# A change to a kernel

A Trainium2 kernel in Tile. Each change is traced through the code before it is run; then its result is given, and at the end why.

## The inputs

From the reference program:

~~~python
D_MODEL = 1024
BATCH = 1
SEQ = 256
DEPTH = 2
D_MIX = D_MODEL
GROUP_DIM = 64
W_A = D_MIX // 4
W_SSD = D_MIX // 2
W_CONF = D_MIX - W_A - W_SSD
A_CONV = 3
SSD_HEAD_DIM = 64
SSD_HEADS = W_SSD // SSD_HEAD_DIM
SSD_GROUPS = 2
SSD_STATE = 128
SSD_CONV = 4
SSD_CHUNK = 128
SSD_XBC = W_SSD + 2 * SSD_GROUPS * SSD_STATE
CONF_KERNEL = 31
IN_COLS = 3 * W_A + W_SSD + SSD_XBC + SSD_HEADS + 2 * W_CONF
D_FF = ((8 * D_MODEL // 3 + 127) // 128) * 128
N_EXPERTS = 8
TOP_K = 2
D_FF_EXPERT = 7 * D_MODEL // 2
MOE_BLOCK = 128
N_DENSE = (DEPTH + 1) // 2
N_MOE = DEPTH // 2
EPS = 1e-5
_SPLITS = list(np.cumsum([W_A, W_A, W_A, W_SSD, SSD_XBC, SSD_HEADS])[:])
kernel_name = "hybrid_shortconv_ssd_conformer_moe"
_drawn_inputs = setup_inputs
def setup_inputs(seed: int = 0) -> dict:
    key = jax.random.key(seed)
    ks = jax.random.split(key, 32)
    f32 = jnp.float32
    def nrm(k, shape, scale):
        return jax.random.normal(k, shape, f32) * scale
    def gain(k, shape):
        return 1.0 + 0.02 * jax.random.normal(k, shape, f32)
    dt0 = jnp.exp(jax.random.uniform(ks[5], (DEPTH, SSD_HEADS), f32,
                                     math.log(1e-3), math.log(1e-1)))
    dt_bias = dt0 + jnp.log(-jnp.expm1(-dt0))
    a_log = jnp.log(jax.random.uniform(ks[6], (DEPTH, SSD_HEADS), f32, 1.0, 16.0))
    return {
        'x': jax.random.normal(ks[0], (BATCH, SEQ, D_MODEL), f32),
        'norm_mix': gain(ks[1], (DEPTH, D_MODEL)),
        'w_in': nrm(ks[2], (DEPTH, D_MODEL, IN_COLS), D_MODEL ** -0.5),
        'conv_a_w': nrm(ks[3], (DEPTH, A_CONV, W_A), A_CONV ** -0.5),
        'conv_ssd_w': nrm(ks[4], (DEPTH, SSD_CONV, SSD_XBC), SSD_CONV ** -0.5),
        'conv_ssd_b': nrm(ks[7], (DEPTH, SSD_XBC), 0.02),
        'dt_bias': dt_bias,
        'a_log': a_log,
        'd_skip': 1.0 + 0.1 * jax.random.normal(ks[8], (DEPTH, SSD_HEADS), f32),
        'ssd_norm_w': gain(ks[9], (DEPTH, W_SSD)),
        'conv_conf_w': nrm(ks[10], (DEPTH, CONF_KERNEL, W_CONF), CONF_KERNEL ** -0.5),
        'conv_conf_b': nrm(ks[11], (DEPTH, W_CONF), 0.02),
        'conf_ln_g': gain(ks[12], (DEPTH, W_CONF)),
        'conf_ln_b': nrm(ks[13], (DEPTH, W_CONF), 0.02),
        'w_out': nrm(ks[14], (DEPTH, D_MIX, D_MODEL), D_MIX ** -0.5),
        'norm_ffn': gain(ks[15], (DEPTH, D_MODEL)),
        'ffn_w_gate': nrm(ks[16], (N_DENSE, D_MODEL, D_FF), D_MODEL ** -0.5),
        'ffn_w_up': nrm(ks[17], (N_DENSE, D_MODEL, D_FF), D_MODEL ** -0.5),
        'ffn_w_down': nrm(ks[18], (N_DENSE, D_FF, D_MODEL), D_FF ** -0.5),
        'moe_router': nrm(ks[19], (N_MOE, D_MODEL, N_EXPERTS), D_MODEL ** -0.5),
        'moe_w_gate': nrm(ks[20], (N_MOE, N_EXPERTS, D_MODEL, D_FF_EXPERT), D_MODEL ** -0.5),
        'moe_w_up': nrm(ks[21], (N_MOE, N_EXPERTS, D_MODEL, D_FF_EXPERT), D_MODEL ** -0.5),
        'moe_w_down': nrm(ks[22], (N_MOE, N_EXPERTS, D_FF_EXPERT, D_MODEL), D_FF_EXPERT ** -0.5),
        'norm_final': gain(ks[23], (D_MODEL,)),
    }
def setup_inputs(seed=0):
    import zlib
    import numpy as np
    out = dict(_drawn_inputs(seed))
    spreads = {}
    factors = {'conf_ln_g': 15.69,
     'conf_ln_b': 7.622,
     'norm_final': 24.463,
     'ssd_norm_w': 3.727,
     'norm_ffn': 5.764}
    for name, (base, spread) in spreads.items():
        noise = np.random.default_rng([zlib.crc32(name.encode()), seed]).standard_normal(out[name].shape)
        drawn = base * np.exp(spread * noise) if base else spread * noise
        out[name] = __import__('jax').numpy.asarray(drawn.astype(out[name].dtype))
    for name, factor in factors.items():
        out[name] = (out[name] * factor).astype(out[name].dtype)
    return out
~~~

## The kernel

This version passes the check below. Parts that the changes do not touch are left out, as marked.

~~~python
from contextlib import ExitStack
import concourse.bass as bass
import concourse.tile as tile
from concourse import mybir
from concourse.bass import ds
from concourse._compat import with_exitstack
F32 = mybir.dt.float32
F32R = mybir.dt.float32r
I32 = mybir.dt.int32
AF = mybir.ActivationFunctionType
OP = mybir.AluOpType
AX = mybir.AxisListType
P = 128
T = 256
D = 1024
KD = D // P
DFF = 2816
E = 8
DFE = 3584
EPS = 1e-5
BIG = 1000.0
RING_A = 3
RING_B = 3
SPLIT = 4
TAP_OFF = -2000
MANUAL = {mybir.EngineType.SP}
@with_exitstack
def hybrid_decoder(
    ctx: ExitStack, tc: tile.TileContext,
    x, norm_mix, w_in, conv_a_w, conv_ssd_w, conv_ssd_b, dt_bias, a_log, d_skip,
    ssd_norm_w, conv_conf_w, conv_conf_b, conf_ln_g, conf_ln_b, w_out, norm_ffn,
    ffn_w_gate, ffn_w_up, ffn_w_down, moe_router, moe_w_gate, moe_w_up, moe_w_down,
    norm_final, out,
):
    nc = tc.nc
    ACT, DVE, PE, POOL = nc.scalar, nc.vector, nc.tensor, nc.gpsimd
    const = ctx.enter_context(tc.tile_pool(name="const", bufs=1))
    ring_a = ctx.enter_context(tc.tile_pool(name="ring_a", bufs=RING_A))
    split = ctx.enter_context(tc.tile_pool(name="split", bufs=SPLIT))
    big = ctx.enter_context(tc.tile_pool(name="big", bufs=1))
    psum = ctx.enter_context(tc.tile_pool(name="psum", bufs=1, space=bass.MemoryType.PSUM))
    t1 = ExitStack()
    work = t1.enter_context(tc.tile_pool(name="work", bufs=1))
    ctx.enter_context(tc.manual_schedule(engines=MANUAL))
    NB = {"A": 4, "B": 2, "C": 2}
    def bank(tag):
        return psum.tile([P, 512], F32, tag=tag, name=f"ps{tag}", bufs=NB[tag])
    units = []
    def cols_unit(w, c0, n):
        units.append(dict(src=w[:, c0:c0 + n].rearrange("(k p) n -> p k n", p=P), k=KD, n=n, kind="col"))
    def rows_unit(w, r0, kt, c0=0, n=D, kind="row"):
        units.append(dict(src=w[r0:r0 + kt * P, c0:c0 + n].rearrange("(k p) n -> p k n", p=P),
                          k=kt, n=n, kind=kind))
    WIN = [(2312, 512), (1792, 512), (1280, 512), (768, 512), (256, 512), (0, 256)]
    FCH = [(0, 2)] + [(f, 4) for f in range(2, DFF // P, 4)]
    def mixer_units(i):
        for c0, n in WIN:
            cols_unit(w_in[i], c0, n)
        for h in range(2):
            rows_unit(w_out[i], 512 * h, 4, kind="raw")
    mixer_units(0)
    U_FFN = len(units)
    FU = {}
    def gu_unit(f0):
        units.append(dict(src=[ffn_w_gate[0][:, f0 * P:f0 * P + 256].rearrange("(k p) n -> p k n", p=P),
                               ffn_w_up[0][:, f0 * P:f0 * P + 256].rearrange("(k p) n -> p k n", p=P)],
                          k=KD, n=512, kind="gu"))
    for c, (f0, nf) in enumerate(FCH):
        for f in range(0, nf, 2):
            FU["gu", c, f] = len(units)
            gu_unit(f0 + f)
        if c:
            FU["dn", c - 1] = len(units)
            rows_unit(ffn_w_down[0], FCH[c - 1][0] * P, FCH[c - 1][1])
    FU["dn", len(FCH) - 1] = len(units)
    rows_unit(ffn_w_down[0], FCH[-1][0] * P, FCH[-1][1])
    U_MIX1 = len(units)
    mixer_units(1)
    N_T1 = len(units)
    MU = {}
    KCH = DFE // 512
    for k in range(E * KCH):
        e, c = divmod(k, KCH)
        for nm, w in (("g", moe_w_gate), ("u", moe_w_up)):
            MU[nm, k] = len(units)
            rows_unit(w[0, e], 0, KD, c * 512, 512, kind="mov")
        for kk in ([k - 1] if k else []) + ([k] if k == E * KCH - 1 else []):
            MU["d", kk] = len(units)
            rows_unit(moe_w_down[0, kk // KCH], (kk % KCH) * 512, 4, kind="mov")
    NU = len(units)
    pieces = []
    for u, d in enumerate(units):
        if d["kind"] == "col":
            sl = [(slice(0, d["k"]), slice(j * P, (j + 1) * P)) for j in range(d["n"] // P)]
        elif d["kind"] == "gu":
            sl = [(slice(0, d["k"]), slice((a * 2 + f) * P, (a * 2 + f + 1) * P)) for f in range(2) for a in range(2)]
        elif d["kind"] == "raw":
            sl = []
        elif d["kind"] == "row":
            w = min(D, 1024 // d["k"])
            sl = [(slice(0, d["k"]), slice(j * w, (j + 1) * w)) for j in range(d["n"] // w)]
        else:
            w = 1024 // d["n"]
            sl = [(slice(j * w, (j + 1) * w), slice(0, d["n"])) for j in range(d["k"] // w)]
        d["p0"] = len(pieces)
        d["np"] = len(sl)
        pieces += [(u, a, b) for a, b in sl]
    FINE = {0, NU - 2, NU - 1}
    class Stream:
        def __init__(self):
            self.loaded = 0
            self.made = 0
            self.limit = RING_A
            self.freed = 0
            self.ring_b = None
            self.b_open = 0
            self.hl = {}
            self.raw = {}
        def place(self, u):
            if self.ring_b is None or u < self.b_open:
                return ring_a, "raw_a"
            r = (u - self.b_open) % (RING_A + RING_B)
            return (self.ring_b, "raw_b") if r < RING_B else (ring_a, "raw_a")
        def load_upto(self, n):
            n = min(n, NU)
            while self.loaded < n:
# ... lines 127 to 129 left out
                t = pool.tile([P, d["k"], d["n"]], F32, tag=tag, name="raw")
# ... lines 131 to 140 left out
        def open_b(self, pool):
            self.ring_b = pool
            self.b_open = self.loaded
            self.limit = RING_A + RING_B
            self.load_upto(self.freed + self.limit)
        def direct(self, u):
            self.load_upto(u + 1)
            return self.raw[u]
        def done(self, u):
            self.raw.pop(u)
            while self.freed < self.loaded and self.freed not in self.raw:
                self.freed += 1
            self.load_upto(self.freed + self.limit)
        def make_upto(self, n):
            n = min(n, len(pieces))
            while self.made < n:
# ... lines 157 to 163 left out
                hi = split.tile(shp, F32R, tag="hi", name="whi")
                lo = split.tile(shp, F32R, tag="lo", name="wlo")
# ... lines 166 to 169 left out
                if p + 1 == units[u]["p0"] + units[u]["np"]:
                    self.done(u)
        def get(self, u, j):
            p = units[u]["p0"] + j
            self.make_upto(p + SPLIT)
            assert self.made > p
            self.hl.pop(p - SPLIT, None)
            return self.hl[p]
    ws = Stream()
    ident = const.tile([P, P], F32, name="ident")
    mask3 = const.tile([P, 3, P], F32, name="mask3")
    upper = mask3[:, 0]
    strict = const.tile([P, P], F32, name="strict")
    ones = const.tile([P, P], F32, name="ones")
    iota_c = const.tile([P, P], F32, name="iota_c")
    before = const.tile([P, E, E], F32, name="before")
    jp = work.tile([P, P], F32, name="jp")
    POOL.iota(jp, pattern=[[1, P]], base=0, channel_multiplier=-1, allow_small_or_imprecise_dtypes=True)
    DVE.tensor_scalar(ident, jp, 0.0, None, op0=OP.is_equal)
    DVE.memset(ones, 1.0)
    xT = big.tile([P, KD, T], F32, tag="x0", name="xT")
    x_tok = big.tile([P, 2, D], F32, tag="x1", name="x_tok")
    nmix0 = work.tile([8, P], F32, name="nmix0")
# ... lines 193 to 197 left out
    POOL.iota(before, pattern=[[1, E], [-1, E]], base=0, channel_multiplier=0, allow_small_or_imprecise_dtypes=True)
    prow = [work.tile([P, P], F32, name=f"prow{i}") for i in range(2)]
    prow2 = work.tile([12, P], F32, name="prow2")
    COL = {}
    wdt = work.tile([P, 2, KD, 8], F32, name="wdt")
    dtb = work.tile([P, 2, 8], F32, name="dtb")
    alg = work.tile([P, 2, 8], F32, name="alg")
    dsk = work.tile([P, 2, 4], F32, name="dsk")
    wr = const.tile([P, KD, E], F32, name="wr")
    def bcast(ap, dims):
        return bass.AP(tensor=ap.tensor, offset=ap.offset, ap=[[0, P]] + dims)
    def prow_load(i):
        r = 0
        for nm, ap, n in (("conf", conv_conf_w[i].rearrange("k c -> (k c)"), 62),
                          ("conv_ssd", conv_ssd_w[i].rearrange("k c -> (k c)"), 32),
                          ("ssd_b", conv_ssd_b[i], 8), ("norm_mix", norm_mix[i], 8), ("norm_ffn", norm_ffn[i], 8),
                          ("conv_a", conv_a_w[i].rearrange("k c -> (k c)"), 6),
                          ("conf_b", conv_conf_b[i], 2), ("ln_g", conf_ln_g[i], 2)):
            (nc.gpsimd if i else nc.scalar).dma_start(prow[i][r:r + n], ap.rearrange("(r c) -> r c", c=P))
            COL[nm] = r
            r += n
# ... lines 219 to 231 left out
    pc = [work.tile([P, P], F32, name=f"pc{i}") for i in range(2)]
    pc2 = work.tile([P, 12], F32, name="pc2")
    pcn = work.tile([P, 8], F32, name="pcn")
    def col(i, nm, j):
        if nm == "ln_b":
            return pc2[:, 2 * i + j:2 * i + j + 1]
        if nm == "ssd_norm":
            return pc2[:, 4 + 4 * i + j:5 + 4 * i + j]
        if nm == "norm_mix" and i == 0:
            return pcn[:, j:j + 1]
        return pc[i][:, COL[nm] + j:COL[nm] + j + 1]
    def tp(dst, src, n=P):
        PE.matmul(dst, lhsT=src, rhs=ident[:n, :n], start=True, stop=True, is_transpose=True)
# ... lines 245 to 257 left out
    DVE.tensor_scalar(strict, jp, 0.0, None, op0=OP.is_gt)
    DVE.tensor_scalar(before, before, 0.0, None, op0=OP.is_gt)
    def load_cols(i):
        ps = bank("C")
        tp(ps[:, 0:P], prow[i])
        DVE.tensor_copy(pc[i], ps[:, 0:P])
        DVE.tensor_tensor(wdt[:, i], wdt[:, i],
                          pc[i][:, COL["norm_mix"]:COL["norm_mix"] + 8, None].to_broadcast([P, KD, 8]), op=OP.mult)
    def load_rest():
        ps = bank("C")
        PE.matmul(ps[:, 0:12], lhsT=prow2, rhs=ident[:12, :12], start=True, stop=True, is_transpose=True)
        DVE.tensor_copy(pc2, ps[:, 0:12])
        load_cols(1)
        DVE.tensor_tensor(wr, wr, pc[1][:, COL["norm_ffn"]:COL["norm_ffn"] + 8, None].to_broadcast([P, KD, E]),
                          op=OP.mult)
    small = [work]
    def sm(n, name, dt=F32):
        return small[0].tile([P, n], dt, tag=name, name=name, bufs=1)
    def rsqrt(y, v):
        n = v.shape[-1]
        yi = sm(n, f"rs_i{n}", I32)
        a = sm(n, f"rs_a{n}")
        DVE.tensor_scalar(yi, v.bitcast(I32), 1, None, op0=OP.arith_shift_right)
        DVE.tensor_scalar(yi, yi, -1, 0x5f3759df, op0=OP.mult, op1=OP.add)
        y0 = yi.bitcast(F32)
        for it in range(3):
            DVE.scalar_tensor_tensor(a, v, -0.5, y0, op0=OP.mult, op1=OP.mult)
            DVE.tensor_tensor(a, a, y0, op=OP.mult)
            DVE.scalar_tensor_tensor(y, a, 1.5, y0, op0=OP.add, op1=OP.mult)
            y0 = y
    def row_bcast(dst, src_cols):
        for t, c in enumerate(src_cols):
            tp(dst[:, t * P:(t + 1) * P], c.to_broadcast([P, P]))
    def mm3(ps, hi, lo, xh, xl, start, stop):
        kw = dict(skip_group_check=True)
        PE.matmul(ps, lhsT=hi, rhs=xh, start=start, stop=False, **kw)
        PE.matmul(ps, lhsT=hi, rhs=xl, start=False, stop=False, **kw)
        PE.matmul(ps, lhsT=lo, rhs=xh, start=False, stop=stop, **kw)
    def rb2(rb):
        return rb[:, None, :].to_broadcast([P, 2, T])
    def scaled_split(i, nm, j, xh, xl):
        w = col(i, nm, j)
        ACT.activation(xh[:, j], xT[:, j], AF.Copy, scale=w)
        DVE.scalar_tensor_tensor(xl[:, j], xT[:, j], w, xh[:, j].bitcast(F32), op0=OP.mult, op1=OP.subtract)
    def squares():
        sq = big.tile([P, KD, T], F32, tag="x1", name="sq")
        ACT.activation(sq, xT, AF.Square)
        for n in (4, 2, 1):
            DVE.tensor_tensor(sq[:, 0:n], sq[:, 0:n], sq[:, n:2 * n], op=OP.add)
        return sq[:, 0]
    def stage_in():
        return (big.tile([P, KD, T], F32R, tag="x2", name="xh"), big.tile([P, KD, T], F32R, tag="x3", name="xl"))
    def tok_sums(ps, src):
        for t in range(2):
            PE.matmul(ps[:, t:t + 1], lhsT=src[:, t * P:(t + 1) * P], rhs=ones[:, 0:1], start=True, stop=True)
    def rstd_from(ps, n, scale, name):
        v = sm(n, name + "v")
        r = sm(n, name)
        DVE.tensor_scalar(v, ps, scale, EPS, op0=OP.mult, op1=OP.add)
        rsqrt(r, v)
        return r
    def rb_from(r, nt=2, name="rb"):
        ps = bank("C")
        row_bcast(ps, [r[:, t:t + 1] for t in range(nt)])
        rb = work.tile([P, nt * P], F32, tag=name, name=name)
        ACT.copy(rb, ps[:, :nt * P])
        return rb
    def proj_pair(u, j0, xh, xl, n=2):
        ps = bank("B").rearrange("p (a l) -> p a l", a=2)
        for a in range(n):
            hi, lo = ws.get(u, j0 + a)
            for k in range(KD):
                mm3(ps[:, a], hi[:, k], lo[:, k], xh[:, k], xl[:, k],
                    start=(a == 0 and k == 0), stop=(k == KD - 1))
        return ps
    def mixer(i, u0, xh, xl, sqs):
        UG, UBC, UX, UZ, UA, UB, UO1, UO2 = range(u0, u0 + 8)
        own = ExitStack()
        mix = own.enter_context(tc.tile_pool(name="mix", bufs=1, side="right", reuse_waits="tile"))
        def wk(shp, nm, bufs=1, dt=F32):
            return mix.tile(shp, dt, tag=nm, name=nm, bufs=bufs)
        def tmp():
            return work.tile([P, 2, T], F32, tag="tmp", name="tmp", bufs=2)
# ... lines 341 to 348 left out
        def conv4(ps, n, c0):
            xp = xps[n % 2]
            DVE.tensor_tensor(xp[:, :, 3:], ps, rb2(rb), op=OP.mult)
            for a in range(2):
                c = c0 + a
                o = act[:, c]
                ACT.activation(o, xp[:, a, 0:T], AF.Identity, scale=col(i, "conv_ssd", c), bias=col(i, "ssd_b", c))
                for k in range(1, 4):
                    DVE.scalar_tensor_tensor(o, xp[:, a, k:k + T], col(i, "conv_ssd", 8 * k + c), o,
                                             op0=OP.mult, op1=OP.add)
                ACT.activation(o, o, AF.Silu)
# ... lines 360 to 364 left out
        rb = rb_from(r)
        val = tmp()
        DVE.tensor_tensor(val, ps_v, rb2(rb), op=OP.mult)
        gat = tmp()
        DVE.tensor_tensor(gat, ps_g, rb2(rb), op=OP.mult)
# ... lines 370 to 385 left out
        psd = bank("C")
# ... lines 387 to 420 left out
        DVE.tensor_scalar(z, ex, 2.0, None, op0=OP.add)
        DVE.reciprocal(z, z)
        DVE.tensor_tensor(z, z, ex, op=OP.mult)
        z2 = sm(16, "dtz2")
        DVE.tensor_tensor(z2, z, z, op=OP.mult)
# ... lines 426 to 429 left out
        DVE.scalar_tensor_tensor(pl, pl, 1.0, z, op0=OP.add, op1=OP.mult)
        DVE.tensor_scalar(v, v, 0.0, None, op0=OP.max)
        dt = sm(16, "dt")
        DVE.scalar_tensor_tensor(dt, pl, 2.0, v, op0=OP.mult, op1=OP.add)
# ... lines 434 to 467 left out
        def y_pair(c2):
            ps = bank("C").rearrange("p (a l) -> p a l", a=2)
            for a in range(2):
                for h in (4 * c2 + 2 * a, 4 * c2 + 2 * a + 1):
                    q = (h % 2) * 64
                    PE.matmul(ps[q:q + 64, a, :], lhsT=xdt[:, 0, h], rhs=mt[h][:, 0:T],
                              start=True, stop=False, skip_group_check=True)
                    PE.matmul(ps[q:q + 64, a, P:T], lhsT=xdt[:, 1, h], rhs=mt[h][:, T:T + P],
                              start=False, stop=True, skip_group_check=True)
            y2 = ys[:, 2 * c2:2 * c2 + 2]
            for a in range(2):
                c = 2 * c2 + a
                DVE.scalar_tensor_tensor(ys[:, c], act[:, c], dsk[:, i, c:c + 1], ps[:, a], op0=OP.mult, op1=OP.add)
            DVE.tensor_tensor(y2, y2, zs[:, 2 * c2:2 * c2 + 2], op=OP.mult)
            s2 = wk([P, 2, T], "s2")
            ACT.activation(s2, y2, AF.Square)
            DVE.tensor_tensor(sqy[:, c2], s2[:, 0], s2[:, 1], op=OP.add)
        for h in range(4):
            decay(h)
# ... lines 487 to 489 left out
        for h in range(4, 8):
            decay(h)
        DVE.tensor_tensor(ac, psa, rb2(rb), op=OP.mult)
        y_pair(1)
        psu = proj_pair(UA, 2, xh, xl)
        u = tmp()
        DVE.tensor_tensor(u, psu, rb2(rb), op=OP.mult)
        DVE.tensor_tensor(ap_[:, :, 2:], ac, u, op=OP.mult)
        pss = bank("C")
        for g in range(2):
            tok_sums(pss[:, 2 * g:2 * g + 2], sqy[:, g])
        rg = rstd_from(pss[:, 0:4], 4, 1.0 / 256, "rg")
        yf = [big.tile([P, 4, T], F32, tag="yh", name="yf", bufs=2) for _ in range(2)]
        ya = yf[0][:, 0:2]
        for c in range(2):
            DVE.tensor_scalar(ya[:, c], ap_[:, c, 0:T], col(i, "conv_a", c), None, op0=OP.mult)
            for k in range(1, 3):
                DVE.scalar_tensor_tensor(ya[:, c], ap_[:, c, k:k + T], col(i, "conv_a", 2 * k + c), ya[:, c],
                                         op0=OP.mult, op1=OP.add)
        DVE.tensor_tensor(ya, ya, rb2(rb), op=OP.mult)
        psb = proj_pair(UB, 0, xh, xl)
        rgb = rb_from(rg, 4, "rgb")
        for c in range(4):
            DVE.scalar_tensor_tensor(yf[(2 + c) // 4][:, (2 + c) % 4], ys[:, c], col(i, "ssd_norm", c), rgb[:, (c // 2) * T:(c // 2 + 1) * T],
                                     op0=OP.mult, op1=OP.mult)
        DVE.tensor_tensor(ya, ya, psb, op=OP.mult)
        acc = [bank("A").rearrange("p (a l) -> p a l", a=2) for _ in range(4)]
        def wo(u, j, k0, n):
            raw = ws.direct(u)
            b = u - UO1
            for a in range(2):
                w = slice(j * 256 + a * P, j * 256 + (a + 1) * P)
                for k in range(k0, k0 + n):
                    PE.matmul(acc[j][:, a], lhsT=raw[:, k, w], rhs=yf[b][:, k],
                              start=(b + k == 0 and a == 0), stop=(b + k == 4), skip_group_check=True)
        for j in range(4):
            wo(UO1, j, 0, 2)
        for j in range(4):
            wo(UO1, j, 2, 2)
        ws.done(UO1)
        ps = bank("C")
        for c in range(2):
            PE.matmul(ps[:, 0:T], lhsT=ones, rhs=conv[:, c], start=(c == 0), stop=(c == 1))
        for c in range(2):
            DVE.scalar_tensor_tensor(conv[:, c], ps[:, 0:T], -1.0 / 256, conv[:, c], op0=OP.mult, op1=OP.add)
        s2 = wk([P, 2, T], "s2")
        ACT.activation(s2, conv, AF.Square)
        DVE.tensor_tensor(s2[:, 0], s2[:, 0], s2[:, 1], op=OP.add)
        wo(UO2, 0, 0, 2)
        wo(UO2, 1, 0, 2)
        pss = bank("C")
        tok_sums(pss, s2[:, 0])
        rc = rstd_from(pss[:, 0:2], 2, 1.0 / 256, "rc")
        wo(UO2, 2, 0, 2)
        wo(UO2, 3, 0, 2)
        rcb = rb_from(rc, 2, "rcb")
        for c in range(2):
            DVE.scalar_tensor_tensor(conv[:, c], conv[:, c], col(i, "ln_g", c), rcb, op0=OP.mult, op1=OP.mult)
            ACT.activation(yf[1][:, 2 + c], conv[:, c], AF.Silu, bias=col(i, "ln_b", c))
        own.close()
        def last(j):
            wo(UO2, j, 2, 2)
            if j == 3:
                ws.done(UO2)
        return acc, last
    def residual(acc, j):
        DVE.tensor_tensor(xT[:, j], xT[:, j], acc[j // 2][:, j % 2], op=OP.add)
    def ffn(xh, xl, sqs):
        ah, al, ps_of = {}, {}, {}
        NC = len(FCH)
        def gu(c, f):
            ps = bank("B").rearrange("p (a l) -> p a l", a=2)
            for a in range(2):
                hi, lo = ws.get(FU["gu", c, f - f % 2], 2 * (f % 2) + a)
                for k in range(KD):
                    mm3(ps[:, a], hi[:, k], lo[:, k], xh[:, k], xl[:, k],
                        start=(a == 0 and k == 0), stop=(k == KD - 1))
            return ps
        def act(c, f, ps):
            g = work.tile([P, 2, T], F32, tag="tmp", name="g", bufs=2)
            DVE.tensor_tensor(g, ps, rb2(rb), op=OP.mult)
            ACT.activation(g[:, 0], g[:, 0], AF.Silu)
            DVE.tensor_tensor(g[:, 0], g[:, 0], g[:, 1], op=OP.mult)
            ACT.copy(ah[c][:, f], g[:, 0])
            DVE.tensor_tensor(al[c][:, f], g[:, 0], ah[c][:, f].bitcast(F32), op=OP.subtract)
        def down(c, j):
            nf = FCH[c][1]
            w = 1024 // nf
            if (j * 256) % w == 0:
                ps_of["dn"] = ws.get(FU["dn", c], j * 256 // w)
            hi, lo = ps_of["dn"]
            o = (j * 256) % w
            for a in range(2):
                q = slice(o + a * P, o + (a + 1) * P)
                for f in range(nf):
                    mm3(acc[j][:, a], hi[:, f, q], lo[:, f, q], ah[c][:, f], al[c][:, f],
                        start=(c == 0 and a == 0 and f == 0), stop=(c == NC - 1 and f == nf - 1))
        for c, (f0, nf) in enumerate(FCH):
            ah[c] = big.tile([P, 4, T], F32R, tag="yh", name="ah", bufs=2)
            al[c] = big.tile([P, 4, T], F32R, tag="yl", name="al", bufs=2)
            for f in range(nf):
                ps = gu(c, f)
                if c == 0 and f == 0:
                    ps_of["first"] = ps
                    pss = bank("C")
                    tok_sums(pss, sqs)
                    r = rstd_from(pss[:, 0:2], 2, 1.0 / D, "rstd")
                    continue
                if c == 0 and f == 1:
                    rb = rb_from(r)
                    act(0, 0, ps_of["first"])
                act(c, f, ps)
            if c == 0:
                acc = [bank("A").rearrange("p (a l) -> p a l", a=2) for _ in range(4)]
            else:
                for j in range(4):
                    down(c - 1, j)
        return acc, lambda j: down(NC - 1, j)
    xh, xl = stage_in()
    for j in range(KD):
        scaled_split(0, "norm_mix", j, xh, xl)
    sqs = squares()
    def close(acc, fn, i, nm):
        xh, xl = stage_in()
        for j in range(4):
            fn(j)
            for c in (2 * j, 2 * j + 1):
                residual(acc, c)
                scaled_split(i, nm, c, xh, xl)
        return xh, xl, squares()
    xh, xl, sqs = close(*mixer(0, 0, xh, xl, sqs), 0, "norm_ffn")
    xh, xl, sqs = close(*ffn(xh, xl, sqs), 1, "norm_mix")
    acc, fn = mixer(1, U_MIX1, xh, xl, sqs)
    rb_pool = ctx.enter_context(tc.tile_pool(name="ring_b", bufs=RING_B, side="right", reuse_waits="tile"))
    wffn = big.tile([P, D], F32, tag="x2", name="wffn")
    nc.gpsimd.dma_start(wffn, bass.AP(tensor=norm_ffn.tensor, offset=norm_ffn.offset + D, ap=[[0, P], [1, D]]))
    ws.open_b(rb_pool)
    xt = big.tile([P, 2, D], F32, tag="x1", name="xt")
    hn = big.tile([P, 2, D], F32, tag="x3", name="hn")
    lps = bank("C")
    tb = {}
    def route(c):
        for t in range(2):
            PE.matmul(lps[:, t * 8:t * 8 + 8], lhsT=xT[:, c, t * P:(t + 1) * P], rhs=wr[:, c],
                      start=(c == 0 and t == 0), stop=(c == KD - 1), skip_group_check=True)
        for t in range(2):
            if c % 4 == 0:
# ... lines 637 to 653 left out
    moe = ctx.enter_context(tc.tile_pool(name="moe", bufs=2, reuse_waits="tile"))
    small[0] = moe
    def sm2(name):
        return sm(16, name).rearrange("p (t e) -> p t e", t=2)
# ... lines 658 to 663 left out
    DVE.tensor_tensor(eq, other, mine, op=OP.is_equal)
    DVE.tensor_tensor(gt, other, mine, op=OP.is_gt)
    DVE.tensor_tensor(eq, eq, before[:, None].to_broadcast([P, 2, E, E]), op=OP.mult)
    DVE.tensor_tensor(gt, gt, eq, op=OP.add)
    rk = sm2("rk")
    DVE.tensor_reduce(rk, gt, op=OP.add, axis=AX.X)
    sel = sm2("sel")
    DVE.tensor_scalar(sel, rk, 1.0, None, op0=OP.is_le)
# ... lines 672 to 674 left out
    slot = moe.tile([P, 2, E], F32, name="slot", bufs=1)
    DVE.scalar_tensor_tensor(slot, sel, -BIG, pps[:, 0:16].rearrange("p (t e) -> p t e", t=2),
                             op0=OP.mult, op1=OP.add)
    io = [moe.tile([P, P], F32, name=f"io{n}", bufs=1) for n in range(2)]
    for n in range(2):
        POOL.tensor_scalar(io[n], iota_c, 1.0, n * 128.0 - BIG, op0=OP.mult, op1=OP.add)
    def onehot(scol, base):
        g = moe.tile([P, 2, P], F32, tag="G", name="G")
        for t in range(2):
            DVE.tensor_scalar(g[:, t], base, scol(t), None, op0=OP.is_equal)
        return g
    gr = moe.tile([P, 2, E, 2], F32, name="gr", bufs=1)
    cnt_i = moe.tile([P, 1], I32, name="cnt_i", bufs=1)
    def gates():
        ss = sm(2, "ss")
        for t in range(2):
            sq = big.tile([P, D], F32, tag="x0", name="sqt")
            ACT.activation(sq, xt[:, t], AF.Square, accum_out=ss[:, t:t + 1])
        r = rstd_from(ss, 2, 1.0 / D, "rstd")
        DVE.tensor_copy(gr[:, :, :, 1], r[:, :, None].to_broadcast([P, 2, E]))
        m = [sm2("m1"), sm2("m2")]
        mv = sm2("mv")
        v12 = sm(4, "v12").rearrange("p (n t) -> p n t", n=2)
        for n in range(2):
            DVE.tensor_scalar(m[n], rk, float(n), None, op0=OP.is_equal)
            DVE.tensor_tensor(mv, m[n], lg, op=OP.mult)
            DVE.tensor_reduce(v12[:, n], mv, op=OP.add, axis=AX.X)
        dv = sm(2, "dv")
        DVE.tensor_tensor(dv, v12[:, 1], v12[:, 0], op=OP.subtract)
        DVE.tensor_tensor(dv, dv, r, op=OP.mult)
        g2 = sm(2, "g2")
        ACT.activation(g2, dv, AF.Exp)
        g1 = sm(2, "g1")
        DVE.tensor_scalar(g1, g2, 1.0, None, op0=OP.add)
        DVE.reciprocal(g1, g1)
        DVE.tensor_tensor(g2, g2, g1, op=OP.mult)
        for n, g in enumerate((g1, g2)):
            DVE.tensor_tensor(m[n], m[n], g[:, :, None].to_broadcast([P, 2, E]), op=OP.mult)
        DVE.tensor_tensor(gr[:, :, :, 0], m[0], m[1], op=OP.add)
        ps = bank("C")
        PE.matmul(ps[:, 0:8], lhsT=ones, rhs=sel[:, 0], start=True, stop=False)
        PE.matmul(ps[:, 0:8], lhsT=ones, rhs=sel[:, 1], start=False, stop=True)
        cnt = sm(1, "cnt")
        DVE.tensor_reduce(cnt, ps[:, 0:8], op=OP.max, axis=AX.X)
        DVE.tensor_copy(cnt_i, cnt)
    def gather(scol, gcol, base):
        g = onehot(scol, base)
        st = {}
        def part(n):
            ps = bank("C").rearrange("p (j l) -> p j l", j=4)
            for j in range(4):
                c = 4 * n + j
                for t in range(2):
                    PE.matmul(ps[:, j], lhsT=hn[:, t, c * P:(c + 1) * P], rhs=g[:, t],
                              start=(j == 0 and t == 0), stop=(t == 1), skip_group_check=True)
            if n == 0:
                st["xh"] = big.tile([P, KD, P], F32R, tag="yh", name="xeh", bufs=2)
                st["xl"] = big.tile([P, KD, P], F32R, tag="yl", name="xel", bufs=2)
            xh, xl = st["xh"], st["xl"]
            ACT.copy(xh[:, 4 * n:4 * n + 4], ps)
            DVE.tensor_tensor(xl[:, 4 * n:4 * n + 4], ps, xh[:, 4 * n:4 * n + 4].bitcast(F32), op=OP.subtract)
        def back():
            ps = bank("C")
            for t in range(2):
                tp(ps[:, t * P:(t + 1) * P], g[:, t])
            for t in range(2):
                PE.matmul(ps[:, T:T + 2], lhsT=g[:, t], rhs=gcol(t), start=(t == 0), stop=(t == 1))
            st["s"] = moe.tile([P, T], F32R, tag="S", name="S")
            ACT.copy(st["s"], ps[:, 0:T])
            gs = moe.tile([P, 2], F32, tag="gs", name="gs")
            DVE.tensor_copy(gs, ps[:, T:T + 2])
            st["g"], st["r"] = gs[:, 0:1], gs[:, 1:2]
        return st, part, back
    def mm_gu(st, piece):
        ps = bank("A")
        xh, xl = st["xh"], st["xl"]
        for k in range(KD):
            hi, lo = piece(k // 2)
            PE.matmul(ps, lhsT=xh[:, k], rhs=hi[:, k % 2], start=(k == 0), stop=False)
            PE.matmul(ps, lhsT=xh[:, k], rhs=lo[:, k % 2], start=False, stop=False)
            PE.matmul(ps, lhsT=xl[:, k], rhs=hi[:, k % 2], start=False, stop=(k == KD - 1))
        return ps
    def swi(st, psg, psu):
        sg = moe.tile([P, 512], F32, tag="sg", name="sg")
        ACT.activation(sg, psg, AF.Silu, scale=st["r"])
        pr = moe.tile([P, 512], F32, tag="pr", name="pr")
        DVE.scalar_tensor_tensor(pr, psu, st["r"], sg, op0=OP.mult, op1=OP.mult)
        return pr
    def turn(pr):
        ps = bank("C")
        for f in range(4):
            tp(ps[:, f * P:(f + 1) * P], pr[:, f * P:(f + 1) * P])
        hh = moe.tile([P, 512], F32R, tag="hh", name="hh")
        hl = moe.tile([P, 512], F32R, tag="hl", name="hl")
        ACT.copy(hh, ps)
        DVE.tensor_tensor(hl, ps, hh.bitcast(F32), op=OP.subtract)
        return hh, hl
    def mm_down(psd, hh, hl, piece, first, last):
        for f in range(4):
            hi, lo = piece(f)
            q = slice(f * P, (f + 1) * P)
            for n, (a, b) in enumerate(((hh, hi), (hh, lo), (hl, hi))):
                for v in range(2):
                    PE.matmul(psd[v], lhsT=a[:, q], rhs=b[:, 0, v * 512:(v + 1) * 512],
                              start=(first and f == 0 and n == 0), stop=(last and f == 3 and n == 2))
    def y_evac(st, psd):
        st["y"] = big.tile([P, 2, D], F32R, tag="x0", name="y")
        y = st["y"]
        for v in range(2):
            q = slice(v * 512, (v + 1) * 512)
            ACT.activation(y[:, 0, q], psd[v], AF.Copy, scale=st["g"])
            DVE.scalar_tensor_tensor(y[:, 1, q], psd[v], st["g"], y[:, 0, q].bitcast(F32),
                                     op0=OP.mult, op1=OP.subtract)
    def scatter(st, t, v):
        ps = bank("C")
        q = slice(v * 512, (v + 1) * 512)
        for i in range(2):
            PE.matmul(ps, lhsT=st["s"][:, t * P:(t + 1) * P], rhs=st["y"][:, i, q], start=(i == 0), stop=(i == 1))
        DVE.tensor_tensor(xt[:, t, q], xt[:, t, q], ps, op=OP.add)
    NCH = DFE // 512
    cur, part, back = gather(lambda t: slot[:, t, 0:1], lambda t: gr[:, t, 0], io[0])
    part(0)
    part(1)
    prev = None
    nxt = None
    pr = None
    last = None
    psd = None
    for k in range(E * NCH):
        e, c = divmod(k, NCH)
        psg = mm_gu(cur, lambda j: ws.get(MU["g", k], j))
        if k == 0:
            gates()
            back()
        if last is not None:
            hh, hl = turn(pr)
        psu = mm_gu(cur, lambda j: ws.get(MU["u", k], j))
        if last is not None:
            st, lc, lk = last
            if lc == 0:
                psd = [bank("B"), bank("B")]
            mm_down(psd, hh, hl, lambda f: ws.get(MU["d", lk], f), lc == 0, lc == NCH - 1)
            if lc == NCH - 1:
                y_evac(st, psd)
                prev = st
        pr = swi(cur, psg, psu)
        last = (cur, c, k)
        if c == 1 and prev is not None:
            for t in range(2):
                for v in range(2):
                    scatter(prev, t, v)
            prev = None
        if e + 1 < E:
            if c == 2:
                nxt, part, back = gather(lambda t: slot[:, t, e + 1:e + 2], lambda t: gr[:, t, e + 1], io[0])
            if c in (3, 4):
                part(c - 3)
            if c == 5:
                back()
            if c == NCH - 1:
                cur = nxt
    hh, hl = turn(pr)
    st, lc, lk = last
    mm_down(psd, hh, hl, lambda f: ws.get(MU["d", lk], f), False, True)
    y_evac(st, psd)
    for t in range(2):
        for v in range(2):
            scatter(st, t, v)
    rv = nc.values_load(cnt_i[0:1, 0:1], min_val=0, max_val=T,
                        skip_runtime_bounds_check_because="a count of 256 tokens")
    with tc.If(rv > P):
        with tc.For_i(0, E, 1) as e:
            sc = moe.tile([P, 2, 1], F32, tag="sc", name="sc", bufs=1)
            gc = moe.tile([P, 2, 2], F32, tag="gc", name="gc", bufs=1)
            for t in range(2):
                DVE.tensor_copy(sc[:, t], slot[:, t, ds(e, 1)])
                DVE.tensor_copy(gc[:, t], gr[:, t, ds(e, 1)].rearrange("p e n -> p (e n)"))
            st, part, back = gather(lambda t: sc[:, t], lambda t: gc[:, t], io[1])
            part(0)
            part(1)
            back()
            def load(src, k, n):
                raw = ring_a.tile([P, k, n], F32, tag="raw_a", name="raw")
                nc.sync.dma_start(raw, src)
                made = {}
                def piece(j):
                    if j not in made:
                        w = 1024 // n
                        hi = split.tile([P, w, n], F32R, tag="hi", name="whi")
                        lo = split.tile([P, w, n], F32R, tag="lo", name="wlo")
                        ACT.copy(hi, raw[:, j * w:(j + 1) * w])
                        DVE.tensor_tensor(lo, raw[:, j * w:(j + 1) * w], hi.bitcast(F32), op=OP.subtract)
                        made[j] = (hi, lo)
                    return made[j]
                return piece
            psd = None
            for c in range(NCH):
                q = slice(c * 512, (c + 1) * 512)
                wg = load(moe_w_gate[0, ds(e, 1), :, q].rearrange("e (k p) n -> p (e k) n", p=P), KD, 512)
                wu = load(moe_w_up[0, ds(e, 1), :, q].rearrange("e (k p) n -> p (e k) n", p=P), KD, 512)
                wd = load(moe_w_down[0, ds(e, 1), q, :].rearrange("e (k p) n -> p (e k) n", p=P), 4, D)
                psg = mm_gu(st, wg)
                psu = mm_gu(st, wu)
                hh, hl = turn(swi(st, psg, psu))
                if c == 0:
                    psd = [bank("B"), bank("B")]
                mm_down(psd, hh, hl, wd, c == 0, c == NCH - 1)
            y_evac(st, psd)
            for t in range(2):
                for v in range(2):
                    scatter(st, t, v)
    wfin = big.tile([P, D], F32, tag="x3", name="wfin")
    nc.sync.dma_start(wfin, bcast(norm_final, [[1, D]]))
    o = big.tile([P, 2, D], F32, tag="x0", name="o")
    ssq = sm(2, "ssq")
    for t in range(2):
        ACT.activation(o[:, t], xt[:, t], AF.Square, accum_out=ssq[:, t:t + 1])
    r = rstd_from(ssq, 2, 1.0 / D, "rstd")
    for t in range(2):
        for v in range(2):
            q = slice(v * 512, (v + 1) * 512)
            DVE.scalar_tensor_tensor(o[:, t, q], xt[:, t, q], r[:, t:t + 1], wfin[:, q], op0=OP.mult, op1=OP.mult)
            nc.sync.dma_start(out[0, t * P:(t + 1) * P, q], o[:, t, q])
_INS = ['x', 'norm_mix', 'w_in', 'conv_a_w', 'conv_ssd_w', 'conv_ssd_b', 'dt_bias', 'a_log', 'd_skip',
        'ssd_norm_w', 'conv_conf_w', 'conv_conf_b', 'conf_ln_g', 'conf_ln_b', 'w_out', 'norm_ffn',
        'ffn_w_gate', 'ffn_w_up', 'ffn_w_down', 'moe_router', 'moe_w_gate', 'moe_w_up', 'moe_w_down',
        'norm_final']
_OUTS = [((1, 256, 1024), 'float32')]
def kernel(**inputs):
# ... lines 904 to 907 left out
    from concourse.bass_utils import run_bass_kernel_spmd as _run
    nc = _bacc.Bacc("TRN2", target_bir_lowering=False, num_devices=1)
    arrays, args = {}, []
    for name in _INS:
        a = _np.ascontiguousarray(inputs[name])
        arrays[f"in_{name}_dram"] = a
        args.append(nc.dram_tensor(f"in_{name}_dram", a.shape, _mybir.dt.from_np(a.dtype), kind="ExternalInput").ap())
    for i, (shape, dtype) in enumerate(_OUTS):
        dt = _mybir.dt.from_np(_np.dtype(dtype))
        args.append(nc.dram_tensor(f"out_{i}_dram", shape, dt, kind="ExternalOutput").ap())
    with _tile.TileContext(nc) as tc:
        hybrid_decoder(tc, *args)
    r = _run(nc, [arrays], core_ids=[0])
    got = tuple(r.results[0][f"out_{i}_dram"] for i in range(len(_OUTS)))
    return got[0]
~~~

## The check

Each version is built for the chip and then run in the instruction-level simulator with its race detector on. The run must end, and the outputs must be finite and agree with the reference within bounds. A version can fail by a data race, a semaphore race, a deadlock, NaN or inf, wrong values, a read of memory that it has not written, or a refusal by the build. The simulator fills memory that was never written with NaN and refuses most reads of bytes that still belong to an earlier tile. Tile gives a tile its slot at its first write; tiles of one tag take their slots in the order in which the code first writes them, while other ready work may be reordered; a deadlock over slots is found when the kernel is built. The race detector takes semaphore waits and drains, with what follows from them, as order. Queue order serves between TensorE's matmuls and transposes, except in the row-tile case below; on another engine it does not order a compute instruction's write after an earlier compute instruction's read, whatever the distance. It also counts as data races, when nothing orders them, two engines on one PSUM bank and 32-partition quadrant, reads included; two matmuls from different row tiles of one tiling mode into one bank and quadrant; and two Pool instructions in which different Q7 cores both read or both write the same 16 partitions, the cores being counted from each operand's start partition. A wait on an engine's compute instruction covers its earlier compute instructions. Most reads of SBUF or PSUM bytes last written under another tensor's name are refused, padding included.

## Change 1, to the kernel above

~~~diff
--- before.py
+++ after.py
@@ -20,7 +20,7 @@
 EPS = 1e-5
 BIG = 1000.0
 RING_A = 3
-RING_B = 3
+RING_B = 4
 SPLIT = 4
 TAP_OFF = -2000
 MANUAL = {mybir.EngineType.SP}
@@ -81,12 +81,18 @@
     KCH = DFE // 512
     for k in range(E * KCH):
         e, c = divmod(k, KCH)
-        for nm, w in (("g", moe_w_gate), ("u", moe_w_up)):
-            MU[nm, k] = len(units)
-            rows_unit(w[0, e], 0, KD, c * 512, 512, kind="mov")
-        for kk in ([k - 1] if k else []) + ([k] if k == E * KCH - 1 else []):
-            MU["d", kk] = len(units)
-            rows_unit(moe_w_down[0, kk // KCH], (kk % KCH) * 512, 4, kind="mov")
+        order = [("g", k), ("u", k), ("d", k - 1)]
+        if k == E * KCH - 1:
+            order = [("g", k), ("d", k - 1), ("u", k), ("d", k)]
+        for nm, kk in order:
+            if kk < 0:
+                continue
+            MU[nm, kk] = len(units)
+            e, c = divmod(kk, KCH)
+            if nm == "d":
+                rows_unit(moe_w_down[0, e], c * 512, 4, kind="mov")
+            else:
+                rows_unit((moe_w_gate if nm == "g" else moe_w_up)[0, e], 0, KD, c * 512, 512, kind="mov")
     NU = len(units)
     pieces = []
     for u, d in enumerate(units):
@@ -319,7 +325,7 @@
     def rb_from(r, nt=2, name="rb"):
         ps = bank("C")
         row_bcast(ps, [r[:, t:t + 1] for t in range(nt)])
-        rb = work.tile([P, nt * P], F32, tag=name, name=name)
+        rb = work.tile([P, 512 if name == "rgb" else T], F32, tag=name, name=name)[:, :nt * P]
         ACT.copy(rb, ps[:, :nt * P])
         return rb
     def proj_pair(u, j0, xh, xl, n=2):
@@ -499,7 +505,7 @@
         for g in range(2):
             tok_sums(pss[:, 2 * g:2 * g + 2], sqy[:, g])
         rg = rstd_from(pss[:, 0:4], 4, 1.0 / 256, "rg")
-        yf = [big.tile([P, 4, T], F32, tag="yh", name="yf", bufs=2) for _ in range(2)]
+        yf = [big.tile([P, 4, T], F32, tag=f"e{n}", name="yf") for n in range(2)]
         ya = yf[0][:, 0:2]
         for c in range(2):
             DVE.tensor_scalar(ya[:, c], ap_[:, c, 0:T], col(i, "conv_a", c), None, op0=OP.mult)
@@ -542,7 +548,7 @@
         rc = rstd_from(pss[:, 0:2], 2, 1.0 / 256, "rc")
         wo(UO2, 2, 0, 2)
         wo(UO2, 3, 0, 2)
-        rcb = rb_from(rc, 2, "rcb")
+        rcb = rb_from(rc, 2, "rgb")
         for c in range(2):
             DVE.scalar_tensor_tensor(conv[:, c], conv[:, c], col(i, "ln_g", c), rcb, op0=OP.mult, op1=OP.mult)
             ACT.activation(yf[1][:, 2 + c], conv[:, c], AF.Silu, bias=col(i, "ln_b", c))
@@ -557,6 +563,8 @@
     def ffn(xh, xl, sqs):
         ah, al, ps_of = {}, {}, {}
         NC = len(FCH)
+        own = ExitStack()
+        fpool = own.enter_context(tc.tile_pool(name="fpool", bufs=2, side="right", reuse_waits="tile"))
         def gu(c, f):
             ps = bank("B").rearrange("p (a l) -> p a l", a=2)
             for a in range(2):
@@ -585,8 +593,8 @@
                     mm3(acc[j][:, a], hi[:, f, q], lo[:, f, q], ah[c][:, f], al[c][:, f],
                         start=(c == 0 and a == 0 and f == 0), stop=(c == NC - 1 and f == nf - 1))
         for c, (f0, nf) in enumerate(FCH):
-            ah[c] = big.tile([P, 4, T], F32R, tag="yh", name="ah", bufs=2)
-            al[c] = big.tile([P, 4, T], F32R, tag="yl", name="al", bufs=2)
+            ah[c] = fpool.tile([P, 4, T], F32R, tag="ah", name="ah")
+            al[c] = fpool.tile([P, 4, T], F32R, tag="al", name="al")
             for f in range(nf):
                 ps = gu(c, f)
                 if c == 0 and f == 0:
@@ -604,7 +612,11 @@
             else:
                 for j in range(4):
                     down(c - 1, j)
-        return acc, lambda j: down(NC - 1, j)
+        def last(j):
+            down(NC - 1, j)
+            if j == 3:
+                own.close()
+        return acc, last
     xh, xl = stage_in()
     for j in range(KD):
         scaled_split(0, "norm_mix", j, xh, xl)
@@ -728,8 +740,8 @@
                     PE.matmul(ps[:, j], lhsT=hn[:, t, c * P:(c + 1) * P], rhs=g[:, t],
                               start=(j == 0 and t == 0), stop=(t == 1), skip_group_check=True)
             if n == 0:
-                st["xh"] = big.tile([P, KD, P], F32R, tag="yh", name="xeh", bufs=2)
-                st["xl"] = big.tile([P, KD, P], F32R, tag="yl", name="xel", bufs=2)
+                st["xh"] = big.tile([P, KD, P], F32R, tag="e0", name="xeh")
+                st["xl"] = big.tile([P, KD, P], F32R, tag="e1", name="xel")
             xh, xl = st["xh"], st["xl"]
             ACT.copy(xh[:, 4 * n:4 * n + 4], ps)
             DVE.tensor_tensor(xl[:, 4 * n:4 * n + 4], ps, xh[:, 4 * n:4 * n + 4].bitcast(F32), op=OP.subtract)
@@ -754,18 +766,19 @@
             PE.matmul(ps, lhsT=xh[:, k], rhs=lo[:, k % 2], start=False, stop=False)
             PE.matmul(ps, lhsT=xl[:, k], rhs=hi[:, k % 2], start=False, stop=(k == KD - 1))
         return ps
+    sp = dict(t=big.tile([P, 4, 512], F32, tag="x2", name="sgpr"), n=0)
     def swi(st, psg, psu):
-        sg = moe.tile([P, 512], F32, tag="sg", name="sg")
+        sp["n"] ^= 1
+        sg, pr = sp["t"][:, sp["n"]], sp["t"][:, 2 + sp["n"]]
         ACT.activation(sg, psg, AF.Silu, scale=st["r"])
-        pr = moe.tile([P, 512], F32, tag="pr", name="pr")
         DVE.scalar_tensor_tensor(pr, psu, st["r"], sg, op0=OP.mult, op1=OP.mult)
         return pr
     def turn(pr):
         ps = bank("C")
         for f in range(4):
             tp(ps[:, f * P:(f + 1) * P], pr[:, f * P:(f + 1) * P])
-        hh = moe.tile([P, 512], F32R, tag="hh", name="hh")
-        hl = moe.tile([P, 512], F32R, tag="hl", name="hl")
+        hh = moe.tile([P, 512], F32R, tag="hh", name="hh", bufs=1)
+        hl = moe.tile([P, 512], F32R, tag="hl", name="hl", bufs=1)
         ACT.copy(hh, ps)
         DVE.tensor_tensor(hl, ps, hh.bitcast(F32), op=OP.subtract)
         return hh, hl
@@ -773,8 +786,8 @@
         for f in range(4):
             hi, lo = piece(f)
             q = slice(f * P, (f + 1) * P)
-            for n, (a, b) in enumerate(((hh, hi), (hh, lo), (hl, hi))):
-                for v in range(2):
+            for v in range(2):
+                for n, (a, b) in enumerate(((hh, hi), (hh, lo), (hl, hi))):
                     PE.matmul(psd[v], lhsT=a[:, q], rhs=b[:, 0, v * 512:(v + 1) * 512],
                               start=(first and f == 0 and n == 0), stop=(last and f == 3 and n == 2))
     def y_evac(st, psd):
@@ -792,54 +805,70 @@
             PE.matmul(ps, lhsT=st["s"][:, t * P:(t + 1) * P], rhs=st["y"][:, i, q], start=(i == 0), stop=(i == 1))
         DVE.tensor_tensor(xt[:, t, q], xt[:, t, q], ps, op=OP.add)
     NCH = DFE // 512
-    cur, part, back = gather(lambda t: slot[:, t, 0:1], lambda t: gr[:, t, 0], io[0])
+    NK = E * NCH
+    def next_gather(e):
+        return gather(lambda t: slot[:, t, e:e + 1], lambda t: gr[:, t, e], io[0])
+    def flush(pr, last, psd):
+        st, lc, lk = last
+        hh, hl = turn(pr)
+        return lambda: mm_down(psd, hh, hl, lambda f: ws.get(MU["d", lk], f), lc == 0, lc == NCH - 1)
+    cur, part, back = next_gather(0)
     part(0)
     part(1)
-    prev = None
-    nxt = None
-    pr = None
-    last = None
-    psd = None
-    for k in range(E * NCH):
+    psd = last = prev = pr = None
+    for k in range(NK):
         e, c = divmod(k, NCH)
         psg = mm_gu(cur, lambda j: ws.get(MU["g", k], j))
         if k == 0:
             gates()
+        if c == 0:
             back()
         if last is not None:
-            hh, hl = turn(pr)
+            if last[1] == 0:
+                psd = [bank("B"), bank("B")]
+            down = flush(pr, last, psd)
+            if k == NK - 1:
+                down()
         psu = mm_gu(cur, lambda j: ws.get(MU["u", k], j))
-        if last is not None:
-            st, lc, lk = last
-            if lc == 0:
-                psd = [bank("B"), bank("B")]
-            mm_down(psd, hh, hl, lambda f: ws.get(MU["d", lk], f), lc == 0, lc == NCH - 1)
-            if lc == NCH - 1:
-                y_evac(st, psd)
-                prev = st
+        nst = cur
+        if c == NCH - 1 and e + 1 < E:
+            nst, part, back = next_gather(e + 1)
+            part(0)
+            part(1)
+        if last is not None and k < NK - 1:
+            down()
+        if last is not None and last[1] == NCH - 1:
+            y_evac(last[0], psd)
+            prev = last[0]
         pr = swi(cur, psg, psu)
         last = (cur, c, k)
+        cur = nst
         if c == 1 and prev is not None:
             for t in range(2):
                 for v in range(2):
                     scatter(prev, t, v)
             prev = None
-        if e + 1 < E:
-            if c == 2:
-                nxt, part, back = gather(lambda t: slot[:, t, e + 1:e + 2], lambda t: gr[:, t, e + 1], io[0])
-            if c in (3, 4):
-                part(c - 3)
-            if c == 5:
-                back()
-            if c == NCH - 1:
-                cur = nxt
-    hh, hl = turn(pr)
-    st, lc, lk = last
-    mm_down(psd, hh, hl, lambda f: ws.get(MU["d", lk], f), False, True)
-    y_evac(st, psd)
-    for t in range(2):
-        for v in range(2):
-            scatter(st, t, v)
+    flush(pr, last, psd)()
+    wfin = rb_pool.tile([P, D], F32, tag="raw_b", name="wfin")
+    nc.sync.dma_start(wfin, bcast(norm_final, [[1, D]]))
+    def finish(st, psd):
+        y_evac(st, psd)
+        o = big.tile([P, 2, D], F32, tag="x2", name="o")
+        ssq = sm(4, "ssq").rearrange("p (t v) -> p t v", t=2)
+        rr = sm(2, "rr")
+        for t in range(2):
+            for v in range(2):
+                scatter(st, t, v)
+                ACT.activation(o[:, t, v * 512:(v + 1) * 512], xt[:, t, v * 512:(v + 1) * 512], AF.Square,
+                               accum_out=ssq[:, t, v:v + 1])
+        DVE.tensor_tensor(rr, ssq[:, :, 0], ssq[:, :, 1], op=OP.add)
+        r = rstd_from(rr, 2, 1.0 / D, "rstd")
+        for t in range(2):
+            for v in range(2):
+                q = slice(v * 512, (v + 1) * 512)
+                DVE.scalar_tensor_tensor(o[:, t, q], xt[:, t, q], r[:, t:t + 1], wfin[:, q], op0=OP.mult, op1=OP.mult)
+                nc.sync.dma_start(out[0, t * P:(t + 1) * P, q], o[:, t, q])
+    finish(last[0], psd)
     rv = nc.values_load(cnt_i[0:1, 0:1], min_val=0, max_val=T,
                         skip_runtime_bounds_check_because="a count of 256 tokens")
     with tc.If(rv > P):
@@ -879,22 +908,7 @@
                 if c == 0:
                     psd = [bank("B"), bank("B")]
                 mm_down(psd, hh, hl, wd, c == 0, c == NCH - 1)
-            y_evac(st, psd)
-            for t in range(2):
-                for v in range(2):
-                    scatter(st, t, v)
-    wfin = big.tile([P, D], F32, tag="x3", name="wfin")
-    nc.sync.dma_start(wfin, bcast(norm_final, [[1, D]]))
-    o = big.tile([P, 2, D], F32, tag="x0", name="o")
-    ssq = sm(2, "ssq")
-    for t in range(2):
-        ACT.activation(o[:, t], xt[:, t], AF.Square, accum_out=ssq[:, t:t + 1])
-    r = rstd_from(ssq, 2, 1.0 / D, "rstd")
-    for t in range(2):
-        for v in range(2):
-            q = slice(v * 512, (v + 1) * 512)
-            DVE.scalar_tensor_tensor(o[:, t, q], xt[:, t, q], r[:, t:t + 1], wfin[:, q], op0=OP.mult, op1=OP.mult)
-            nc.sync.dma_start(out[0, t * P:(t + 1) * P, q], o[:, t, q])
+            finish(st, psd)
 _INS = ['x', 'norm_mix', 'w_in', 'conv_a_w', 'conv_ssd_w', 'conv_ssd_b', 'dt_bias', 'a_log', 'd_skip',
         'ssd_norm_w', 'conv_conf_w', 'conv_conf_b', 'conf_ln_g', 'conf_ln_b', 'w_out', 'norm_ffn',
         'ffn_w_gate', 'ffn_w_up', 'ffn_w_down', 'moe_router', 'moe_w_gate', 'moe_w_up', 'moe_w_down',
~~~

### Trace

**1. The hunks, in order.**
- `RING_B` 3 to 4: tag `raw_b` gets 4 slots; `limit` becomes 7.
- MoE unit order: unchanged except the last trip, g55, d54, u55, d55.
- `rb_from`: the tile is allocated wider for name `rgb` and sliced.
- `yf`: tags `e0`, `e1` of `big`, one slot each.
- `rcb`: moves to tag `rgb`.
- `ffn`: new right-side pool `fpool` for `ah`, `al`, closed in `last(3)`.
- `xeh`, `xel`: tags `e0`, `e1`, one slot each.
- `sg`, `pr`: views of one tile `sgpr`, tag `x2`, made once.
- `hh`, `hl`: one slot each.
- `mm_down`: loops `v` and `n` swapped.
- Main loop: gather moved to `c == 6`, `back()` to `c == 0`; `wfin` moves to tag `raw_b`; new `finish` with `o` on tag `x2`.
- The loop under `tc.If` ends in `finish(st, psd)`; the old tail goes.

**2. Weight stream order.** `get` calls `make_upto(p + 4)`, and `hi`, `lo` have 4 slots, so pieces must be consumed in index order. Each `mov` unit has 4 pieces: g and u have k=8, w=2; d has k=4, w=1.
- Trip 0 consumes g0, u0; the list holds g0, u0 (d of -1 skipped).
- Trip 20 consumes g20, u20, then `down()` for d19; the list matches.
- Trip 55 calls `down()` before `psu`: g55, d54, u55, then `flush` d55; the list matches.

The reassigned `e, c` are recomputed each trip. `load_upto` and `make_upto` are partly left out.

**3. `rb_from` and `rgb`.** With `nt=4` the allocation is 512 wide and fully written. `rcb` gets a 512-wide tile, and only `[:, :256]` is written and read. Does `rcb` wait on a reader of `rgb` that comes later? The last read of `rgb` is the `ssd_norm` loop, written before `rcb`. No cycle.

**4. `e0`, `e1`.** `yf` is 4 × 256 × 4 = 4096 bytes; `xeh` is 8 × 128 × 4 = 4096 bytes. `yf[1]` is last read by `wo(UO2, j, 2, 2)`, before the next mixer or the first gather writes these tags. In the MoE loop the gather for expert e+1 writes `xeh` at `c == 6`, after `psu = mm_gu(cur, ...)`, which is the last reader of expert e's pair. `swi` reads only `st["r"]`. The single slot is free in program order.

**5. `fpool`.** `ah[c]` is first written in `act(c, 0)`. Its slot's earlier owner `ah[c-2]` is read by `down(c-2)`, written at the end of trip c-1. `mix` is closed before `ffn` starts, and `fpool` closes before mixer 1 opens `mix`. The nesting holds.

**6. Space.** `big` drops `yh`, `yl` (16 KiB) and adds `e0`, `e1` (8 KiB). `moe` drops 8 KiB of `sg`, `pr` and 4 KiB of `hh`, `hl`. `raw_b` adds 16 KiB. The MoE phase nets 4 KiB less. The full total cannot be formed from the printed lines.

**7. `hh`, `hl`, banks, flags.** `turn` in trip k writes `hh` after `down()` of trip k-1 has read the previous one. The `B` banks for a new `psd` are taken when `last[1] == 0`, one trip after `y_evac` read the old pair. In `mm_down`, each bank `psd[v]` still gets `start` on its own first matmul (`f == 0`, `n == 0`). The Trainium skill, "PSUM — Partial Sum Buffer", states that such a flag clears bits only in its own bank, so the two sums stay independent.

**8. `back()` at `c == 0`.** For k=0 it follows `gates()`, which writes `gr`. For k=7 it sets `st["r"]` before `swi(cur, ...)`. Tags `S` and `gs` have 2 slots. S of expert 2 is written at k=14, and S of expert 0 was last read by the scatter at k=8. `y_evac(last[0])` at k=7 reads expert 0's `gs` while expert 1's sits in the other slot. This closes.

**9. `sgpr` in the main loop.** `sp["n"]` gives 1 at k=0 (`sg` column 1, `pr` column 3), then 0 at k=1. `turn(pr)` reads the column written one trip earlier. The tile is 4 × 512 × 4 = 8192 bytes and shares the one `x2` slot with `wffn`, whose use lies in the left-out `route` lines before `sgpr` is written.

**10. Who holds tag `x2` after the main loop?** `big` is `tc.tile_pool(name="big", bufs=1)`, and neither `x2` line overrides it:
- `sp = dict(t=big.tile([P, 4, 512], F32, tag="x2", name="sgpr"), n=0)`
- `o = big.tile([P, 2, D], F32, tag="x2", name="o")`

Program order:
1. `swi` at k=0 first writes `sgpr`, which takes the slot.
2. `finish(last[0], psd)` writes `o` with the `AF.Square` activation. `o` needs the slot, so `sgpr` must be released.
3. Inside `tc.If` and `tc.For_i`, `turn(swi(st, psg, psu))` runs `sg, pr = sp["t"][:, ...]`. It writes and reads the same `sgpr` tile, because nothing makes a new one.

A tile's release depends on all its accessors, so `sgpr` is released only after the accesses in the `If` block.

**11. Can `o` simply be deferred past the `If`?** The block is scheduled as one unit, without interleaving. Its body calls `finish` again, and that call allocates:
- a second `o` of tag `x2`;
- a new `ssq`, `rr` and `rstd`, each with `bufs=1` from `sm`.

Tiles of one tag are first written in code order, so the first `o` precedes the loop's `o`. The loop's `ssq` needs the release of the first `ssq`, which is written through `accum_out` by the same activation that writes the first `o`. The block's scatters also update `xt`, which that activation reads first. So the first `o` write waits for the release of `sgpr`, that release waits for the `If` block, and the block waits for the first `o` write. The cycle is static and does not depend on whether `rv > P` at run time.

**12. Remaining places.** `wfin` is written by its DMA before any read, and its tag is not allocated in the `If` body, whose `load` uses `raw_a`. `ssq[:, t, v]` has all four columns written before `rr` reads them. The repeated DMAs to `out` in the loop would be a possible ordering question, but only at run time.

**13. Weighing.** Steps 2 to 9 close. The slot cycle on `x2` is certain on every schedule and is met while the kernel is built, ahead of any run-time fault. The forecast is a deadlock over the `x2` slot, reported by the build.

Verdict before the run: it deadlocks (chance of passing: 7 in 100).

### Result

The version deadlocked.

~~~text
DeadlockException: Deadlock detected!
Tile o_13009 (needed by I-13016, InstActivation from kernel.py::862) is waiting for a slot of tag 'x2' of pool 'big' (bufs=1); all of that tag's slots are held by sgpr_4736.
If the tiles on a line above must be live at the same time, raise bufs= for their tag or give some of them another tag.
  line 932, in kernel: with _tile.TileContext(nc) as tc:
~~~

## Trying a fix

Steps 10 and 11 found it: o_13009 is the first `finish`'s `o`, I-13016 its Square activation, and sgpr_4736 the single `x2` holder that `swi` in the `For_i` body still uses. The body needs its own `sgpr`, so that the outer one is released before `o`.

~~~diff
--- before.py
+++ after.py
@@ -874,4 +874,5 @@
     with tc.If(rv > P):
         with tc.For_i(0, E, 1) as e:
+            sp["t"] = big.tile([P, 4, 512], F32, tag="x2", name="sgpr")
             sc = moe.tile([P, 2, 1], F32, tag="sc", name="sc", bufs=1)
             gc = moe.tile([P, 2, 2], F32, tag="gc", name="gc", bufs=1)
~~~

Tag `x2` now goes outer `sgpr`, first `o`, loop `sgpr`, loop `o`, each finished before the next first write. No slot or space is added, and every `swi` in the body writes its columns before reading them. The single-buffered `ssq`, `rr` and `y` follow the same order. What remains is the now repeated `finish` inside the loop, with its stores to `out`, and any fault that the deadlock hid; these weigh less than the closed cycle. Chance of passing: 85 in 100.

The patched version passed the check.

The run confirms the cure: with a fresh `sgpr` in the `For_i` body, the outer one is released before the first `o` and the build ends. The patch adds one order: the body's `sgpr` waits for the first `o` and its stores. Moving `o` to a tag that the block does not still use is a possible second place, untested; `x3` would close a like cycle through `hn`, which the body's `gather` reads. The run does not show whether `rv > P` held, and the patched version was not run on a chip.

## Why change 1 failed

What decides is that, with `bufs=1`, a tile captured in a closure holds its slot until its last use in the code, however far from its first. Before the change, `sg` and `pr` were fresh `moe` tiles at each call, and `o` had tag `x0` and was made after the block. The cycle comes from the tile lifetimes that the code states, and no order of the build satisfies it. No value in `sgpr` crosses from the main loop into the block, because each `swi` writes its columns before they are read, so a new tile in the body loses nothing.

On a chip. The build stops while the instructions are being ordered, so no program exists and nothing reaches a chip.

The trace in hindsight. The forecast was right; steps 10 and 11 decided it. Step 2 rested on the partly left-out `load_upto` and `make_upto`, step 9 on the left-out readers of `wffn`, and step 6 could form no space total. The patched version keeps those lines and passes, which settles these doubts for the build and the simulator only. The repeated DMAs to `out` of step 12 stay in it, once per expert; the loop's `o` is first written only after the first `o` is released, and so after its stores to `out` have landed, which orders these two sets of stores by the code. No message shows whether the branch `rv > P` was taken, so the run is not shown to have exercised the loop's stores.

To carry over. When per-call tiles are replaced by views of one long-lived tile in a single-slot tag, list its last access, including those in later `tc.If` or `tc.For_i` bodies, and look for another tile of that tag whose first write stands before it in the code. The build deadlocks if that last access must wait for that write, for example through data, through another slot, through an engine order that `manual_schedule` fixes or because a block is scheduled as one unit; otherwise the write can be deferred past it.
